# A change to a kernel

A Trainium2 kernel in raw Bass. Each change is traced through the code before it is run; then its result is given, and at the end why.

## The inputs

From the reference program:

~~~python
D_MODEL = 2048
BATCH = 1
SEQ = 256
DEPTH = 2
N_MIXERS = 2
RMS_EPS = 1e-6
LN_EPS = 1e-5
CONV_WIDTH = 31
DA_HEADS = 8
DA_HEAD_DIM = D_MODEL // (2 * DA_HEADS)
DA_V_DIM = 2 * DA_HEAD_DIM
ROPE_THETA = 500000.0
ROT_DIM = DA_HEAD_DIM // 4
Q_BLOCK = 128
D_FF = 5504
FFN_CONV_WIDTH = 3
N_CONF = (DEPTH + 1) // 2
N_ATTN = DEPTH // 2
kernel_name = "hybrid_conformer_diffattn_convffn"
_drawn_inputs = setup_inputs
def setup_inputs(seed: int = 0) -> dict:
    key = jax.random.key(seed)
    ks = jax.random.split(key, 32)
    f32 = jnp.float32
    D, F = D_MODEL, D_FF
    def nrm(k, shape, scale):
        return jax.random.normal(k, shape, f32) * scale
    x = jax.random.normal(ks[0], (BATCH, SEQ, D), f32)
    positions = jnp.broadcast_to(jnp.arange(SEQ, dtype=jnp.int32)[None, :], (BATCH, SEQ))
    return {
        "x": x,
        "positions": positions,
        "norm_mix": 1.0 + nrm(ks[1], (DEPTH, D), 0.01),
        "norm_ffn": 1.0 + nrm(ks[2], (DEPTH, D), 0.01),
        "norm_final": 1.0 + nrm(ks[3], (D,), 0.01),
        "conv_w_in": nrm(ks[4], (N_CONF, D, 2 * D), D ** -0.5),
        "conv_b_in": nrm(ks[5], (N_CONF, 2 * D), 0.01),
        "conv_dw": nrm(ks[6], (N_CONF, CONV_WIDTH, D), CONV_WIDTH ** -0.5),
        "conv_dw_b": nrm(ks[7], (N_CONF, D), 0.01),
        "conv_ln_g": 1.0 + nrm(ks[8], (N_CONF, D), 0.01),
        "conv_ln_b": nrm(ks[9], (N_CONF, D), 0.01),
        "conv_w_out": nrm(ks[10], (N_CONF, D, D), D ** -0.5),
        "conv_b_out": nrm(ks[11], (N_CONF, D), 0.01),
        "attn_w_qkv": nrm(ks[12], (N_ATTN, D, 2 * DA_HEADS * DA_HEAD_DIM * 2 + DA_HEADS * DA_V_DIM), D ** -0.5),
        "attn_lq1": nrm(ks[13], (N_ATTN, DA_HEAD_DIM), 0.1),
        "attn_lk1": nrm(ks[14], (N_ATTN, DA_HEAD_DIM), 0.1),
        "attn_lq2": nrm(ks[15], (N_ATTN, DA_HEAD_DIM), 0.1),
        "attn_lk2": nrm(ks[16], (N_ATTN, DA_HEAD_DIM), 0.1),
        "attn_subln_g": 1.0 + nrm(ks[17], (N_ATTN, DA_V_DIM), 0.01),
        "attn_w_o": nrm(ks[18], (N_ATTN, DA_HEADS * DA_V_DIM, D), (DA_HEADS * DA_V_DIM) ** -0.5),
        "ffn_w_gate": nrm(ks[19], (DEPTH, D, F), D ** -0.5),
        "ffn_w_up": nrm(ks[20], (DEPTH, D, F), D ** -0.5),
        "ffn_dw": nrm(ks[21], (DEPTH, FFN_CONV_WIDTH, F), FFN_CONV_WIDTH ** -0.5),
        "ffn_dw_b": nrm(ks[22], (DEPTH, F), 0.01),
        "ffn_w_down": nrm(ks[23], (DEPTH, F, D), F ** -0.5),
    }
def setup_inputs(seed=0):
    import zlib
    import numpy as np
    out = dict(_drawn_inputs(seed))
    spreads = {}
    factors = {'norm_mix': 5.653,
     'norm_ffn': 6.009,
     'norm_final': 34.613,
     'conv_b_in': 5.719,
     'conv_ln_g': 5.95,
     'conv_ln_b': 5.543,
     'conv_b_out': 9.286,
     'attn_lq1': 64.0,
     'attn_lk1': 51.52,
     'attn_subln_g': 64.0,
     'ffn_dw_b': 8.0,
     'conv_dw_b': 6.0,
     'attn_lq2': 5.556,
     'attn_lk2': 6.058}
    for name, (base, spread) in spreads.items():
        noise = np.random.default_rng([zlib.crc32(name.encode()), seed]).standard_normal(out[name].shape)
        drawn = base * np.exp(spread * noise) if base else spread * noise
        out[name] = __import__('jax').numpy.asarray(drawn.astype(out[name].dtype))
    for name, factor in factors.items():
        out[name] = (out[name] * factor).astype(out[name].dtype)
    return out
~~~

## The kernel

This version passes the check below. Parts that the changes do not touch are left out, as marked.

~~~python
from contextlib import ExitStack
import numpy as np
import concourse.bass as bass
from concourse import mybir
P = 128
F32 = mybir.dt.float32
F32R = mybir.dt.float32r
I32 = mybir.dt.int32
ALU = mybir.AluOpType
ACT = mybir.ActivationFunctionType
AX = mybir.AxisListType
HEADS = 8
# ... lines 13 to 17 left out
STAGES = 4
PIECES = 4
BANKS = 4
BLOCK_TILES = 16
PI_INT = int("3243F6A8885A308D313198A2E03707344A4093822299F31D0082EFA98EC4E6C89", 16)
def two_pi_pieces(scale_log2, count=5, bits=13):
# ... lines 24 to 36 left out
    forward, inverse, kernel = [np.ones(n)], [np.ones(n) / n], [np.ones(n)]
# ... lines 38 to 46 left out
    forward, inverse, kernel = (np.array(m) for m in (forward, inverse, kernel))
# ... lines 48 to 58 left out
        self.engine, self.sem, self.base, self.i, self.per, self.k = engine, sem, 0, 0, 0, 0
# ... lines 60 to 65 left out
    def mark(self, instruction):
        instruction.then_inc(self.sem, 1)
        self.k += 1
        return self.k
    def value(self, k):
        return self.base + self.i * self.per + k
    def wait(self, k=None):
        self.engine.wait_ge(self.sem, self.value(self.k if k is None else k))
def trunk(nc, x_in, positions, norm_mix, norm_ffn, norm_final, conv_w_in, conv_b_in, conv_dw, conv_dw_b,
          conv_ln_g, conv_ln_b, conv_w_out, conv_b_out, attn_w_qkv, attn_lq1, attn_lk1, attn_lq2, attn_lk2,
          attn_subln_g, attn_w_o, ffn_w_gate, ffn_w_up, ffn_dw, ffn_dw_b, ffn_w_down, rope_rows, dft_rows, out):
    _, T, D = x_in.shape
    F = ffn_w_gate.shape[2]
    TAPS = conv_dw.shape[1]
    FTAPS = ffn_dw.shape[1]
    KD, KF, TB = D // P, F // P, T // P
    FPAD = FTAPS - 1
    HALF = (3 * (P + TAPS - 1) // 2 - 1) // 2
    SCALE = float(P) ** -0.5
    ROT = 32
    assert T == 256 and TB == 2 and KD == 16 and D == HEADS * 2 * P and F % P == 0 and KF % 2 == 1
    WIDE = 4 * P
    KB = BLOCK_TILES // 4
    CH = D // WIDE
    ND = (KF + KB - 1) // KB
    NB = {"conv_in": KD // KB, "conv_out": KD // KB, "down0": ND, "v": KD // KB, "wo": KD // KB, "down1": ND}
    B, C = {}, {}
# ... lines 93 to 96 left out
        B[name], C[name] = blocks, units
# ... lines 98 to 106 left out
    def depth(n):
        return KF - KB * (ND - 1) if n in SHORT else KB
    def columns(n):
        return [WIDE * min(KB // 2, depth(n) - h) for h in (0, KB // 2)]
    CONSTS = 6
    CORR, n = {}, 0
# ... lines 113 to 119 stand in the diff
        OPER[name], n = n, n + count
    OPER["end"] = n
    STAT = {name: n for n, name in enumerate(["input", "conv_out", "down0", "wo", "down1"])}
    with ExitStack() as ctx:
        def sb(name, shape, dt=F32, stack=ctx):
            return stack.enter_context(nc.sbuf_tensor("sb_" + name, shape, dt))
        def sem(name):
            return ctx.enter_context(nc.semaphore(name))
        sb("lead", [P, 224])
        stage = sb("stage", [P, STAGES, BLOCK_TILES * P])
# ... lines 130 to 137 left out
        ident = sb("ident", [P, P])
        ones = sb("ones", [P, P])
# ... lines 140 to 146 left out
        corr = sb("corr", [P, BANKS, T])
# ... lines 148 to 152 left out
        par_c = sb("par_c", [P, 2 * KD + 2])
# ... lines 154 to 161 left out
        ln_sum = sb("ln_sum", [P, TB, CH, 6])
        ln_mean = sb("ln_mean", [P, TB, 2])
        ln_root = sb("ln_root", [P, TB])
        sb("edge", [P, 8])
        conv_mem = ExitStack()
        conv_op = sb("conv_op", [P, KD, 2 * T], F32R, stack=conv_mem)
        conv_mem.close()
# ... lines 169 to 192 stand in the diff
        attn_mem = ExitStack()
        heads_op = sb("heads_op", [P, KD, 2 * T], F32R, stack=attn_mem)
        probs_t = sb("probs_t", [P, HEADS, 3 * P], stack=attn_mem)
# ... lines 196 to 212 left out
        o_n = sb("o_n", [P, 2, 2 * T], stack=attn_mem)
        attn_mem.close()
# ... lines 215 to 220 stand in the diff
            sem, ["par_d_loaded", "par_c_loaded", "par_f_loaded", "rope_loaded", "lam_loaded", "stored"])
        hi_ready, lo_ready, pieces_done = map(sem, ["hi_ready", "lo_ready", "pieces_done"])
        evacuated = sem("evacuated")
        corr_ready = sem("corr_ready")
        gate_ready, gate_acted = sem("gate_ready"), sem("gate_acted")
        value_ready, operand_hi, operand_ready = map(sem, ["value_ready", "operand_hi", "operand_ready"])
        squared, sq_ready, root_ready, diag_row_ready, stat_ready, rms_ready = map(
            sem, ["squared", "sq_ready", "root_ready", "diag_row_ready", "stat_ready", "rms_ready"])
        resid_turned = sem("resid_turned")
        bias_loaded, gain_loaded, gained, const_ready = map(sem, ["bias_loaded", "gain_loaded", "gained", "const_ready"])
        consts_ready = sem("consts_ready")
# ... lines 232 to 235 left out
        gate_opened, glu_ready, glu_high, glu_split, forward_done = map(
            sem, ["gate_opened", "glu_ready", "glu_high", "glu_split", "forward_done"])
        prod_ready, prod_high, prod_split, inverse_done, conv_kept = map(
            sem, ["prod_ready", "prod_high", "prod_split", "inverse_done", "conv_kept"])
        ln_ready, ln_rooted, ln_scaled, ln_turned, ln_silu = map(
            sem, ["ln_ready", "ln_rooted", "ln_scaled", "ln_turned", "ln_silu"])
# ... lines 242 to 245 left out
        angle_ready, angle_abs, angle_acted, lam_summed, lam_exped = map(
            sem, ["angle_ready", "angle_abs", "angle_acted", "lam_summed", "lam_exped"])
# ... lines 248 to 255 left out
        w_in_r = rows_of(conv_w_in[0])
# ... lines 257 to 260 left out
        value_t = [t[:, :, :].rearrange("p a t -> p (a t)") for t in (summed, scaled)]
        block = ctx.enter_context(nc.Block())
        @block.sync
        def _(sp):
# ... lines 265 to 283 left out
            def up(base, layer):
                with sp.Fori(0, KF // 2) as i:
                    up_turn(i, base, layer)
                up_turn(KF // 2, base, layer, 1)
            def conv_in_block(at):
                c, j = ORDER["conv_in"][at]
# ... lines 290 to 297 stand in the diff
                    sp.dma_start(in_rows[:, c % 2, n, :], v[:, cols].to_broadcast([P, WIDE])
                                 ).then_inc(in_rows_loaded, 16)
            width = D // X_PARTS
            for h in range(X_PARTS):
                sp.dma_start(resid[:, :, h * width:(h + 1) * width],
# ... lines 303 to 305 left out
            sp.dma_start(rows_t[:, :], conv_dw[0]).then_inc(taps_loaded, 16)
            sp.dma_start(dft_in[:, :, :], dft_rows).then_inc(dft_loaded, 16)
# ... lines 308 to 311 left out
            for v, at in ((conv_ln_g, 0), (conv_ln_b, KD), (attn_subln_g, 2 * KD)):
                v = v[0].rearrange("(c p) -> c p", p=P)
                sp.dma_start(rows_c[at:at + v.shape[0], :], v).then_inc(par_c_loaded, 16)
            for n, v in enumerate((attn_lq1, attn_lq2, attn_lk1, attn_lk2)):
                sp.dma_start(lam_rows[:, n, :], v[0:1, :].to_broadcast([P, P])).then_inc(lam_loaded, 16)
            for layer in range(2):
                sp.dma_start(rows_f[layer * KF:(layer + 1) * KF, 0:FTAPS, :],
                             ffn_dw[layer].rearrange("k (c p) -> c k p", p=P)).then_inc(par_f_loaded, 16)
                sp.dma_start(rows_f[layer * KF:(layer + 1) * KF, FTAPS, :],
# ... lines 321 to 328 stand in the diff
                sp.wait_ge(pieces_done, 2 * B["conv_out"])
                sp.dma_start(bias_rows[:, :], conv_b_out[0:1, :].to_broadcast([P, D])).then_inc(bias_loaded, 16)
            wide("conv_out", w_out_r, load_bias)
# ... lines 332 to 351 left out
        def _(pool):
# ... lines 353 to 389 left out
        def _(act):
            at = 0
            for v in (norm_mix.rearrange("l (c p) -> (l c) p", p=P), norm_ffn.rearrange("l (c p) -> (l c) p", p=P)):
                act.dma_start(rows_d[at:at + v.shape[0], :], v).then_inc(par_d_loaded, 16)
# ... lines 394 to 396 left out
            def warm_up(func, at=0):
                nc.scalar.activation(warm[:, at:at + 1], const[:, 0:1], func)
# ... lines 399 to 405 stand in the diff
                nc.scalar.activation(w_hi[:, (2 * first + h) % PIECES, 0:size],
                                     stage[:, first % STAGES, off:off + size], ACT.Copy).then_inc(hi_ready, 1)
            def copy_corr(i, base_block, block_n, chunk_n, corr_n):
                act.wait_ge(pieces_done, 2 * 4 * i + 2 * (base_block + block_n) + 2)
                nc.scalar.activation(corr[:, chunk_n % BANKS, :], acc[:, chunk_n % BANKS, T:2 * T],
                                     ACT.Copy).then_inc(corr_ready, 1)
            def operand(i, dst, src, scale, oper):
                nc.scalar.activation(dst, src, ACT.Copy, scale=scale).then_inc(operand_hi, 1)
            def squares(n, c, unit0):
                for b in range(TB):
                    act.wait_ge(evacuated, BANKS + unit0 + TB * c + b + 1)
# ... lines 417 to 419 left out
            def rms_root(n):
                act.wait_ge(sq_ready, n + 1)
                nc.scalar.activation(row_scale[:, n, :], sq_sum[:, n, :], ACT.Sqrt, bias=const[:, 0:1],
                                     scale=1.0 / D).then_inc(root_ready, 1)
# ... lines 424 to 433 left out
            def open_gate(c):
                for b in range(TB):
                    act.wait_ge(evacuated, BANKS + 4 * c + b + 1)
                    nc.scalar.activation(gate_t[b], gate_t[b], ACT.Sigmoid).then_inc(gate_opened, 1)
            def glu_hi(c):
# ... lines 439 to 452 stand in the diff
                                     aux[0:HALF, n % BANKS, :], ACT.Copy).then_inc(taps_kept, 1)
            act.wait_ge(par_kept, 1)
# ... lines 455 to 462 left out
            for at in range(len(ORDER["conv_in"]) - 1):
# ... lines 464 to 476 left out
                if at == 7:
                    act.wait_ge(dft_loaded, 16)
# ... lines 479 to 490 stand in the diff
                                         scale=-1.0).then_inc(angle_acted, 1)
                    nc.scalar.activation(sin_t[:, :], sin_t[:, :], ACT.Sin, scale=rope_c[:, 1:2]).then_inc(angle_acted, 1)
            last = CH - 1
            glu_hi(last)
            prod_hi(last, 0)
            prod_hi(last, 1)
            hi(0, (0, B["conv_out"] + 1), 0)
            warm_up(ACT.Sqrt)
            hi(0, (0, B["conv_out"] + 1), 1)
            for b in range(TB):
                act.wait_ge(ln_ready, b + 1)
# ... lines 502 to 528 stand in the diff
                        hi(0, (0, m + 2), 0)
                    if before is not None and gain is not None:
                        norm_hi(n, before, gain)
                    if ahead <= at + 2 and m + 2 < BLOCKS:
                        hi(0, (0, m + 2), 1)
                    if at == CH * NB[name] - 2:
                        warm_up(ACT.Sqrt)
                squares(n, CH - 1, C[name])
                if gain is not None:
                    norm_hi(n, CH - 1, gain)
                rms_root(n)
# ... lines 540 to 542 left out
            def up_turn(i, name, layer, first=None, pairs=2):
                for e in range(pairs):
# ... lines 545 to 555 left out
                    nc.scalar.activation(acted[:, e, :], scaled[:, e, :], ACT.Silu,
                                         bias=par_f[:, layer, bass.ds(FTAPS * KF + f, 1)]).then_inc(gate_acted, 1)
                    copy_corr(i, B[name], 2 * e + 1, C[name] + 2 * e + 1, 0)
                    hi(i, (4, n + 3), 1)
            def up(name, layer, before):
                up_turn(0, name, layer, before)
                warm_up(ACT.Silu)
                with act.Fori(1, KF // 2) as i:
# ... lines 564 to 570 stand in the diff
                for e in range(2):
                    for b in range(TB):
                        if e == 0 and b == 0:
                            act.wait_ge(biased, i)
                        lo, up_ = (0, P) if b == 0 else (P, 3 * P)
                        nc.scalar.activation(expo[:, e, lo:up_], score[:, e, lo:up_], ACT.Exp,
                                             bias=biases[:, 2 * e + b:2 * e + b + 1], scale=SCALE,
# ... lines 578 to 645 left out
        def _(dve):
            own = Steps(dve, dve_step)
            def lo(i, n, h):
                per, first = n
                size, off = columns(first)[h], h * columns(first)[0]
                dve.wait_ge(hi_ready, 2 * per * i + 2 * first + h + 1)
                slot = (2 * first + h) % PIECES
                nc.vector.tensor_tensor(w_lo[:, slot, 0:size], stage[:, first % STAGES, off:off + size],
                                        w_hi[:, slot, 0:size].bitcast(F32), ALU.subtract).then_inc(lo_ready, 1)
# ... lines 655 to 692 left out
            def keep_gate(c):
                dve.wait_ge(in_rows_loaded, 16 * 3 * (c + 1))
                dve.wait_ge(pieces_done, 2 * (8 * c + 4))
                for b in range(TB):
                    nc.vector.scalar_tensor_tensor(out=gate_t[b], in0=acc[:, b, :], scalar=row_scale[:, 0, b:b + 1],
                                                   in1=in_rows[:, c % 2, 0, :], op0=ALU.mult,
                                                   op1=ALU.add).then_inc(evacuated, 1)
            def glu(c):
                dve.wait_ge(pieces_done, 2 * (8 * c + 8))
                for b in range(TB):
# ... lines 703 to 739 stand in the diff
            lo(0, (0, 0), 1)
            lo(0, (0, 1), 0)
            x_lo(1)
            lo(0, (0, 1), 1)
            for at in range(len(ORDER["conv_in"]) - 1):
# ... lines 745 to 751 left out
                    row_scales(STAT["input"], True)
                if j == 4:
# ... lines 754 to 765 stand in the diff
                    nc.vector.tensor_tensor(dft_lo[:, :, :], dft_in[:, 0:6, :], dft_hi[:, :, :].bitcast(F32),
                                            ALU.subtract).then_inc(dft_ready, 1)
                if at == 8:
                    keep(1, par_c[:, :], aux[:, 1, 0:2 * KD + 2])
                    dve.wait_ge(par_turned, 3)
                    for k in range(FTAPS + 1):
                        ins = nc.vector.tensor_copy(par_f[:, :, k * KF:(k + 1) * KF],
                                                    aux[:, 0, k * 2 * KF:(k + 1) * 2 * KF
                                                        ].rearrange("p (l f) -> p l f", l=2))
                    ins.then_inc(par_kept, 1)
# ... lines 776 to 806 stand in the diff
            for q in range(CH):
                for b in range(TB):
                    if q == 0:
                        own.wait(b + 1)
# ... lines 811 to 823 stand in the diff
                    ins = nc.vector.tensor_tensor(resid[:, b, WIDE * c:WIDE * (c + 1)],
                                                  resid[:, b, WIDE * c:WIDE * (c + 1)],
                                                  bias_rows[:, WIDE * c:WIDE * (c + 1)], ALU.add)
                    own.mark(ins)
            def evict(name, c, at):
                dve.wait_ge(pieces_done, 2 * (B[name] + at + 1))
                for b in range(TB):
                    cols = resid[:, b, WIDE * c:WIDE * (c + 1)]
                    unit = C[name] + TB * c + b
                    nc.vector.tensor_tensor(cols, acc[:, unit % BANKS, :], cols, ALU.add).then_inc(evacuated, 1)
# ... lines 834 to 838 left out
            def regain(c):
                dve.wait_ge(gain_loaded, 16)
                dve.wait_ge(squared, TB * (CH * STAT["down1"] + c + 1))
                for b in range(TB):
# ... lines 843 to 855 stand in the diff
                        norm_low(name, before, gain)
                    if at in ends:
                        evict(name, ends[at], at)
                    if ahead <= at + 2 and m + 2 < BLOCKS:
                        lo(0, (0, m + 2), 1)
                    if gain is None and at - 2 in ends:
                        regain(ends[at - 2])
                    if bias and at < CH:
                        add_bias(at)
                        if at == CH - 1:
                            own.wait()
                            own.done()
                row_squares(STAT[name])
                if gain is not None:
                    norm_low(name, CH - 1, gain)
                    row_scales(STAT[name])
# ... lines 872 to 918 left out
            def up(name, layer, before):
# ... lines 920 to 926 left out
                own.done(KF // 2 - 1)
                own.turn(0, steps)
# ... lines 929 to 935 stand in the diff
                own.mark(nc.vector.tensor_copy(table[:, :], rms_t[:, :]))
                own.wait()
                dve.wait_ge(angle_acted, 2)
                own.mark(nc.vector.tensor_tensor(table[0:ROT, :], cos_t[:, :], rms_t[0:ROT, :], ALU.mult))
                own.mark(nc.vector.tensor_tensor(sin_r[:, :], sin_t[:, :], rms_t[0:ROT, :], ALU.mult))
                own.wait()
# ... lines 942 to 1073 left out
        def _(pe):
# ... lines 1075 to 1126 left out
            def turn_resid(name, c):
# ... lines 1128 to 1131 left out
                for f in range(4):
                    k = 4 * c + f
                    for b in range(TB):
                        ins = nc.tensor.transpose(aux[:, f, b * P:(b + 1) * P], resid[:, b, k * P:(k + 1) * P],
                                                  ident[:, :])
                    ins.then_inc(resid_turned, 1)
            def project(name, operand, tiles, arrivals, between=None, turn=True):
                for at, (c, j) in enumerate(ORDER[name]):
                    before = ENDS[name].get(at - 1) if turn else None
                    wide_block(name, at, operand, tiles, arrivals if c == 0 else (),
                               None if before is None else lambda: turn_resid(name, before), between)
            def stat(n):
                pe.wait_ge(diag_row_ready, TB * n)
                for b in range(TB):
                    ins = nc.tensor.matmul(aux[:, 3, T + b * P:T + (b + 1) * P], ones[:, :], diag_row[:, b, :],
                                           start=True, stop=True)
# ... lines 1148 to 1154 stand in the diff
                    if q:
                        pe.wait_ge(operand_ready, OPER["x"] + k + 1 - BANKS)
                    for b in range(TB):
                        ins = nc.tensor.transpose(aux[:, k % BANKS, b * P:(b + 1) * P], resid[:, b, k * P:(k + 1) * P],
                                                  ident[:, :])
                    ins.then_inc(x_turned, 1)
# ... lines 1161 to 1170 left out
            def turn_params():
# ... lines 1172 to 1175 left out
                for k in range(FTAPS + 1):
                    ins = turn_rows(0, k * 2 * KF, rows_f[:, k, :], 2 * KF)
                ins.then_inc(par_turned, 1)
            def triple(out, stationary, moving, begin, end):
                (s_hi, s_lo), (m_hi, m_lo) = stationary, moving
                nc.tensor.matmul(out, s_hi, m_hi, start=begin, stop=False)
                nc.tensor.matmul(out, s_hi, m_lo, start=False, stop=False)
                return nc.tensor.matmul(out, s_lo, m_hi, start=False, stop=end)
            def forward(c):
# ... lines 1185 to 1211 stand in the diff
                    turn_x(at + 1)
            for at in range(len(ORDER["conv_in"])):
                c, j = divmod(at, 8)
                halfway = None
                if 4 <= at < 8:
# ... lines 1217 to 1231 stand in the diff
                        pe.wait_ge(ln_silu, k + 1 - BANKS)
                    for b in range(TB):
# ... lines 1234 to 1240 stand in the diff
                block_mm(0, 4, B[name] + 1, C[name] + 1, normed, halfway=lambda: stat(STAT[before]))
                for j in range(2, 4):
                    block_mm(0, 4, B[name] + j, C[name] + j, normed)
# ... lines 1244 to 1254 left out
            def scores(i):
                pe.wait_ge(qk_ready, 4 * i)
                for e in range(2):
                    nc.tensor.matmul(aux[:, e, 0:P], qk_t[:, e, 0:P], qk_t[:, 2 + e, 0:P], start=True, stop=True)
                    ins = nc.tensor.matmul(aux[:, e, P:3 * P], qk_t[:, e, P:2 * P], qk_t[:, 2 + e, :], start=True,
# ... lines 1260 to 1361 left out
~~~

## The check

Each version is built for the chip and then run in the instruction-level simulator with its race detector on. The run must end, and the outputs must be finite and agree with the reference within bounds. A version can fail by a data race, a semaphore race, a deadlock, NaN or inf, wrong values, a read of memory that it has not written, or a refusal by the build. The simulator fills memory that was never written with NaN and refuses most reads of bytes that still belong to an earlier tile.

## Change 1, to the kernel above

~~~diff
--- before.py
+++ after.py
@@ -113,7 +113,7 @@
     for name, count in [("up0", 2 * KF), ("qk", 2 * KD), ("v", 0), ("up1", 2 * KF)]:
         CORR[name], n = n, n + count
     GATE = {"up0": 0, "up1": KF}
-    BATCH = 2
+    BATCH = 1
     OPER, n = {}, 0
     for name, count in [("x", KD), ("norm", KD // BATCH), ("conv_out", KD), ("up0", KF), ("down0", KD), ("attn", KD),
                         ("wo", KD), ("up1", KF)]:
@@ -169,24 +169,24 @@
         conv_mem = ExitStack()
         glu_op = sb("glu_op", [P, TB, 2, WIDE], F32R, stack=conv_mem)
         prod_op = sb("prod_op", [P, TB, 2, 2, WIDE], F32R, stack=conv_mem)
-        prod = sb("prod", [P, 2, WIDE], stack=conv_mem)
+        prod = sb("prod", [P, TB * 2, WIDE], stack=conv_mem)
         in_rows = sb("in_rows", [P, 2, 3, WIDE], stack=conv_mem)
         tap_rows = sb("tap_rows", [P, 2, D], stack=conv_mem)
         dft_hi = sb("dft_hi", [P, 6, P], F32R, stack=conv_mem)
         dft_lo = sb("dft_lo", [P, 6, P], F32R, stack=conv_mem)
         conv = sb("conv", [P, TB, D], stack=conv_mem)
-        rows_d = sb("rows_d", [4 * KD, P], stack=conv_mem)
         rows_c = sb("rows_c", [2 * KD + 2, P], stack=conv_mem)
         rows_f = sb("rows_f", [2 * KF, FTAPS + 1, P], stack=conv_mem)
         pos_i = sb("pos_i", [ROT, T], I32, stack=conv_mem)
         turns_2pi = sb("turns_2pi", [ROT, T], stack=conv_mem)
-        lam_rows = sb("lam_rows", [P, 4, P], stack=conv_mem)
-        lam_prod = sb("lam_prod", [P, 2, P], stack=conv_mem)
-        lam_sum = sb("lam_sum", [P, 2], stack=conv_mem)
-        lam_exp = sb("lam_exp", [P, 2], stack=conv_mem)
         conv_mem.close()
         start_mem = ExitStack()
-        sb("before_prod_op", [P, TB * 2 * WIDE], stack=start_mem)
+        lam_rows = sb("lam_rows", [P, 4, P], stack=start_mem)
+        lam_prod = sb("lam_prod", [P, 2, P], stack=start_mem)
+        lam_sum = sb("lam_sum", [P, 8], stack=start_mem)
+        lam_exp = sb("lam_exp", [P, 8], stack=start_mem)
+        rows_d = sb("rows_d", [4 * KD, P], stack=start_mem)
+        sb("before_prod_op", [P, TB * 2 * WIDE - 7 * P - 16], stack=start_mem)
         dft_in = sb("dft_in", [P, 8, P], stack=start_mem)
         rows_t = sb("rows_t", [TAPS, D], stack=start_mem)
         start_mem.close()
@@ -215,6 +215,7 @@
         hidden = sb("hidden", [P, KF, 2 * T], F32R)
         acc = ctx.enter_context(nc.psum_tensor("acc", [P, BANKS, 2 * T], F32))
         aux = ctx.enter_context(nc.psum_tensor("aux", [P, 4, 2 * T], F32))
+        first_landed = sem("first_landed")
         landed = [sem(f"landed{s}") for s in range(STAGES)]
         x_loaded = [sem(f"x_loaded{h}") for h in range(X_PARTS)]
         par_d_loaded, par_c_loaded, par_f_loaded, rope_loaded, lam_loaded, stored = map(
@@ -290,8 +291,12 @@
                 first = WIDE * (c // 2) + (0 if c % 2 else D)
                 if at >= STAGES:
                     sp.wait_ge(lo_ready, 2 * (at - STAGES) + 2)
-                sp.dma_start(stage[:, at % STAGES, :].rearrange("p (k n) -> p k n", n=WIDE),
-                             w_in_r[:, KB * j:KB * (j + 1), first:first + WIDE]).then_inc(landed[at % STAGES], 16)
+                dst = stage[:, at % STAGES, :].rearrange("p (k n) -> p k n", n=WIDE)
+                at_half = KB // 2 if at == 0 else 0
+                if at_half:
+                    sp.dma_start(dst[:, 0:at_half, :], w_in_r[:, 0:at_half, first:first + WIDE]).then_inc(first_landed, 16)
+                sp.dma_start(dst[:, at_half:KB, :], w_in_r[:, KB * j + at_half:KB * (j + 1), first:first + WIDE]
+                             ).then_inc(landed[at % STAGES], 16)
             def load_in_rows(c):
                 cols = slice(WIDE * c, WIDE * (c + 1))
                 for n, v in enumerate((conv_b_in[0:1, D:2 * D], conv_b_in[0:1, 0:D], conv_dw_b[0:1, :])):
@@ -321,8 +326,8 @@
                              ffn_dw_b[layer].rearrange("(c p) -> c p", p=P)).then_inc(par_f_loaded, 16)
             for at in range(2 * STAGES, len(ORDER["conv_in"])):
                 conv_in_block(at)
-                if at in (18, 26):
-                    c = 2 + (at - 18) // 8
+                if at in (19, 27):
+                    c = 2 + (at - 19) // 8
                     sp.wait_ge(conv_kept, TB * (c - 1))
                     load_in_rows(c)
             def load_bias():
@@ -399,7 +404,9 @@
             def hi(i, n, h):
                 per, first = n
                 size, off = columns(first)[h], h * columns(first)[0]
-                if h == 0:
+                if first == 0 and h == 0:
+                    act.wait_ge(first_landed, 16)
+                elif h == 0 or first == 0:
                     act.wait_ge(landed[first % STAGES], 16 * (per // STAGES * i + first // STAGES + 1))
                 if 2 * first + h >= PIECES:
                     act.wait_ge(pieces_done, 2 * per * i + 2 * first + h + 1 - PIECES)
@@ -439,14 +446,14 @@
                 for b in range(TB):
                     act.wait_ge(glu_ready, TB * c + b + 1)
                     if c:
-                        act.wait_ge(forward_done, TB * (c - 1) + b + 1)
+                        act.wait_ge(forward_done, 4 * (c - 1) + 2 * b + 2)
                     nc.scalar.activation(glu_op[:, b, 0, :], value_t[b], ACT.Copy).then_inc(glu_high, 1)
             def prod_hi(c, b):
                 if c:
                     act.wait_ge(inverse_done, TB * c)
                 for m in range(2):
                     act.wait_ge(prod_ready, 4 * c + 2 * b + m + 1)
-                    nc.scalar.activation(prod_op[0:HALF, b, m, 0, :], prod[0:HALF, m, :], ACT.Copy).then_inc(prod_high, 1)
+                    nc.scalar.activation(prod_op[0:HALF, b, m, 0, :], prod[0:HALF, 2 * b + m, :], ACT.Copy).then_inc(prod_high, 1)
             def keep_taps(n):
                 act.wait_ge(taps_turned, n + 1)
                 nc.scalar.activation(tap_rows[0:HALF, n % 2, WIDE * (n // 2):WIDE * (n // 2 + 1)],
@@ -479,12 +486,12 @@
                     nc.scalar.activation(dft_hi[:, :, :], dft_in[:, 0:6, :], ACT.Copy).then_inc(dft_high, 1)
                 if c > 0 and j == 0:
                     glu_hi(c - 1)
-                if c > 0 and j in (2, 3):
-                    prod_hi(c - 1, j - 2)
+                if c > 0 and j in (3, 4):
+                    prod_hi(c - 1, j - 3)
                 hi(0, (0, at + 2), 1)
-                if at == 13:
+                if at == 6:
                     act.wait_ge(lam_summed, 1)
-                    nc.scalar.activation(lam_exp[:, :], lam_sum[:, :], ACT.Exp).then_inc(lam_exped, 1)
+                    nc.scalar.activation(lam_exp[:, 0:2], lam_sum[:, 0:2], ACT.Exp).then_inc(lam_exped, 1)
                 if at == 15:
                     act.wait_ge(angle_abs, 1)
                     nc.scalar.activation(cos_t[:, :], cos_t[:, :], ACT.Sin, bias=const[0:ROT, 2:3],
@@ -502,27 +509,28 @@
                 nc.scalar.activation(ln_root[:, b:b + 1], ln_mean[:, b, 1:2], ACT.Sqrt,
                                      bias=const[:, 1:2]).then_inc(ln_rooted, 1)
             warm_up(ACT.Silu, 1)
-            for k in range(KD):
-                act.wait_ge(ln_turned, k + 1)
-                if k >= BANKS:
-                    act.wait_ge(operand_ready, OPER["norm"] + (k - BANKS) // BATCH + 1)
-                nc.scalar.activation(corr[:, k % BANKS, :], aux[:, k % BANKS, 0:T], ACT.Silu,
-                                     bias=par_c[:, KD + k:KD + k + 1], scale=par_c[:, k:k + 1]).then_inc(ln_silu, 1)
-                if k % BATCH == BATCH - 1:
+            def norm_quarter(q):
+                for k in range(4 * q, 4 * q + 4):
+                    act.wait_ge(ln_turned, k + 1)
+                    if k >= BANKS:
+                        act.wait_ge(operand_ready, OPER["norm"] + k - BANKS + 1)
+                    nc.scalar.activation(corr[:, k % BANKS, :], aux[:, k % BANKS, 0:T], ACT.Silu,
+                                         bias=par_c[:, KD + k:KD + k + 1], scale=par_c[:, k:k + 1]).then_inc(ln_silu, 1)
                     act.wait_ge(ln_silu, k + 1)
-                    k0 = k + 1 - BATCH
-                    nc.scalar.activation(conv_op[:, k0:k + 1, 0:T], corr[:, k0 % BANKS:k0 % BANKS + BATCH, :],
-                                         ACT.Copy).then_inc(operand_hi, 1)
+                    nc.scalar.activation(conv_op[:, k, 0:T], corr[:, k % BANKS, :], ACT.Copy).then_inc(operand_hi, 1)
+            norm_quarter(0)
             def norm_hi(n, c, gain):
                 for f in range(4):
                     k = 4 * c + f
                     act.wait_ge(resid_turned, 4 * CH * (n - 1) + k + 1)
                     operand(0, normed[:, k, 0:T], aux[:, f, 0:T], par_d[:, gain * KD + k:gain * KD + k + 1], 0)
-            def project(name, gain, ahead=2):
+            def project(name, gain, ahead=2, norm=None):
                 n, ends = STAT[name], ENDS[name]
                 for at in range(CH * NB[name]):
                     m = B[name] + at
                     before = ends.get(at - 1)
+                    if norm and at % 2 and at < 2 * CH - 1:
+                        norm(at // 2 + 1)
                     if before is not None:
                         squares(n, before, C[name])
                     if ahead <= at + 2 and m + 2 < BLOCKS:
@@ -564,7 +572,7 @@
                     up_turn(i, name, layer)
                 up_turn(KF // 2, name, layer, pairs=1)
                 hidden_high(KF // 2, name, 0)
-            project("conv_out", 2)
+            project("conv_out", 2, norm=norm_quarter)
             up("up0", 0, "conv_out")
             project("down0", 1)
             def exps(i):
@@ -703,37 +711,40 @@
                     nc.vector.scalar_tensor_tensor(out=value_t[b], in0=acc[:, TB + b, :], scalar=row_scale[:, 0, b:b + 1],
                                                    in1=in_rows[:, c % 2, 1, :], op0=ALU.mult,
                                                    op1=ALU.add).then_inc(evacuated, 1)
-                for b in range(TB):
+                    if b:
+                        glu_lo(c, b - 1)
                     dve.wait_ge(evacuated, BANKS + 4 * c + TB + b + 1)
                     dve.wait_ge(gate_opened, TB * c + b + 1)
                     nc.vector.tensor_tensor(value_t[b], value_t[b], gate_t[b], ALU.mult).then_inc(glu_ready, 1)
-            def glu_lo(c):
-                for b in range(TB):
-                    dve.wait_ge(glu_high, TB * c + b + 1)
-                    nc.vector.tensor_tensor(glu_op[:, b, 1, :], value_t[b], glu_op[:, b, 0, :].bitcast(F32),
-                                            ALU.subtract).then_inc(glu_split, 1)
+                glu_lo(c, TB - 1)
+            def glu_lo(c, b):
+                dve.wait_ge(glu_high, TB * c + b + 1)
+                nc.vector.tensor_tensor(glu_op[:, b, 1, :], value_t[b], glu_op[:, b, 0, :].bitcast(F32),
+                                        ALU.subtract).then_inc(glu_split, 1)
             def multiply(c, b):
-                dve.wait_ge(forward_done, TB * c + b + 1)
-                if c or b:
-                    dve.wait_ge(prod_split, 4 * c + 2 * b)
                 for m in range(2):
-                    nc.vector.tensor_tensor(prod[0:HALF, m, :], aux[0:HALF, 2 * b + m, :],
+                    dve.wait_ge(forward_done, 4 * c + 2 * b + m + 1)
+                    if c:
+                        dve.wait_ge(prod_split, 4 * c + 2 * b + m - 3)
+                    nc.vector.tensor_tensor(prod[0:HALF, 2 * b + m, :], aux[0:HALF, 2 * b + m, :],
                                             tap_rows[0:HALF, m, WIDE * c:WIDE * (c + 1)],
                                             ALU.mult).then_inc(prod_ready, 1)
             def prod_lo(c, b):
                 for m in range(2):
                     dve.wait_ge(prod_high, 4 * c + 2 * b + m + 1)
-                    nc.vector.tensor_tensor(prod_op[0:HALF, b, m, 1, :], prod[0:HALF, m, :],
+                    nc.vector.tensor_tensor(prod_op[0:HALF, b, m, 1, :], prod[0:HALF, 2 * b + m, :],
                                             prod_op[0:HALF, b, m, 0, :].bitcast(F32),
                                             ALU.subtract).then_inc(prod_split, 1)
-            def keep_conv(c):
-                for b in range(TB):
-                    dve.wait_ge(inverse_done, TB * c + b + 1)
-                    nc.vector.tensor_tensor(conv[:, b, WIDE * c:WIDE * (c + 1)], aux[:, b, :], in_rows[:, c % 2, 2, :],
-                                            ALU.add).then_inc(conv_kept, 1)
-                for b in range(TB):
-                    dve.wait_ge(conv_kept, TB * c + b + 1)
-                    own.mark(nc.vector.bn_stats(ln_sum[:, b, c, :], conv[:, b, WIDE * c:WIDE * (c + 1)]))
+            def keep_conv(c, b, banks):
+                dve.wait_ge(inverse_done, TB * c + b + 1)
+                nc.vector.tensor_tensor(conv[:, b, WIDE * c:WIDE * (c + 1)], banks[:, b, :], in_rows[:, c % 2, 2, :],
+                                        ALU.add).then_inc(conv_kept, 1)
+                dve.wait_ge(conv_kept, TB * c + b + 1)
+                own.mark(nc.vector.bn_stats(ln_sum[:, b, c, :], conv[:, b, WIDE * c:WIDE * (c + 1)]))
+            def norm_split(k):
+                dve.wait_ge(operand_hi, OPER["norm"] + k + 1)
+                nc.vector.tensor_tensor(conv_op[:, k, T:2 * T], corr[:, k % BANKS, :],
+                                        conv_op[:, k, 0:T].bitcast(F32), ALU.subtract).then_inc(operand_ready, 1)
             own.turn(0, 1 + 3 + TB * CH)
             lo(0, (0, 0), 0)
             x_lo(0)
@@ -754,12 +765,12 @@
                     keep_gate(c)
                 if c > 0 and j == 0:
                     glu(c - 1)
-                    glu_lo(c - 1)
-                if c > 0 and j in (2, 3):
-                    multiply(c - 1, j - 2)
-                    prod_lo(c - 1, j - 2)
-                if c > 0 and j == 5:
-                    keep_conv(c - 1)
+                if c > 0 and j in (3, 4):
+                    multiply(c - 1, j - 3)
+                    prod_lo(c - 1, j - 3)
+                if 0 < c < CH - 1 and j == 6:
+                    for b in range(TB):
+                        keep_conv(c - 1, b, aux)
                 lo(0, (0, at + 2), 1)
                 if at == 7:
                     dve.wait_ge(dft_high, 1)
@@ -776,31 +787,33 @@
                     dve.wait_ge(par_kept, 3)
                     own.mark(nc.vector.tensor_scalar(subln[:, :], par_c[:, 2 * KD:2 * KD + 2], 1.0 - LAMBDA_INIT, None,
                                                      ALU.mult))
-                if at == 12:
+                if at == 6:
                     dve.wait_ge(lam_loaded, 64)
                     own.mark(nc.vector.tensor_tensor(lam_prod[:, :, :], lam_rows[:, 0:2, :], lam_rows[:, 2:4, :], ALU.mult))
                     own.wait()
-                    nc.vector.tensor_reduce(lam_sum[:, :], lam_prod[:, :, :], AX.X, ALU.add).then_inc(lam_summed, 1)
-                if at == 14:
+                    nc.vector.tensor_reduce(lam_sum[:, 0:2], lam_prod[:, :, :], AX.X, ALU.add).then_inc(lam_summed, 1)
+                if at == 7:
                     dve.wait_ge(lam_exped, 1)
                     own.mark(nc.vector.tensor_tensor(lam_neg[:, :], lam_exp[:, 1:2], lam_exp[:, 0:1], ALU.subtract))
                     own.wait()
                     own.mark(nc.vector.tensor_scalar(lam_neg[:, :], lam_neg[:, :], LAMBDA_INIT, None, ALU.subtract))
+                if at == 14:
                     dve.wait_ge(angle_ready, 1)
                     nc.vector.tensor_tensor(cos_t[:, :], cos_t[:, :], sin_t[:, :], ALU.max).then_inc(angle_abs, 1)
             last = CH - 1
             glu(last)
-            glu_lo(last)
             for b in range(TB):
                 multiply(last, b)
                 prod_lo(last, b)
+            for b in range(TB):
+                keep_conv(last - 1, b, acc)
             lo(0, (0, B["conv_out"] + 1), 0)
-            keep_conv(last)
-            own.wait()
+            for b in range(TB):
+                keep_conv(last, b, aux)
+                own.wait()
+                nc.vector.bn_aggr(ln_mean[:, b, :], ln_sum[:, b, :, :]).then_inc(ln_ready, 1)
             own.done()
             own.turn(0, TB)
-            for b in range(TB):
-                nc.vector.bn_aggr(ln_mean[:, b, :], ln_sum[:, b, :, :]).then_inc(ln_ready, 1)
             for b in range(TB):
                 dve.wait_ge(ln_rooted, b + 1)
                 own.mark(nc.vector.reciprocal(ln_root[:, b:b + 1], ln_root[:, b:b + 1]))
@@ -811,13 +824,16 @@
                     cols = conv[:, b, WIDE * q:WIDE * (q + 1)]
                     nc.vector.tensor_scalar(cols, cols, ln_mean[:, b, 0:1], ln_root[:, b:b + 1], ALU.subtract,
                                             ALU.mult).then_inc(ln_scaled, 1)
+                if q == 1:
+                    for k in range(2):
+                        norm_split(k)
+                    lo(0, (0, B["conv_out"] + 1), 1)
             own.done()
-            lo(0, (0, B["conv_out"] + 1), 1)
-            for n in range(KD // BATCH):
-                dve.wait_ge(operand_hi, OPER["norm"] + n + 1)
-                k0 = BATCH * n
-                nc.vector.tensor_tensor(conv_op[:, k0:k0 + BATCH, T:2 * T], corr[:, k0 % BANKS:k0 % BANKS + BATCH, :],
-                                        conv_op[:, k0:k0 + BATCH, 0:T].bitcast(F32), ALU.subtract).then_inc(operand_ready, 1)
+            for k in range(2, 4):
+                norm_split(k)
+            def norm_quarter(q):
+                for k in range(4 * q, 4 * q + 4):
+                    norm_split(k)
             def add_bias(c):
                 dve.wait_ge(bias_loaded, 16)
                 for b in range(TB):
@@ -843,13 +859,15 @@
                     cols = resid[:, b, WIDE * c:WIDE * (c + 1)]
                     nc.vector.tensor_tensor(cols, cols, gain_rows[:, WIDE * c:WIDE * (c + 1)],
                                             ALU.mult).then_inc(gained, 1)
-            def project(name, gain, bias=False, ahead=2):
+            def project(name, gain, bias=False, ahead=2, norm=None):
                 ends = ENDS[name]
                 if bias:
                     own.turn(0, TB * CH)
                 for at in range(CH * NB[name]):
                     m = B[name] + at
                     before = ends.get(at - 1)
+                    if norm and at % 2 and at < 2 * CH - 1:
+                        norm(at // 2 + 1)
                     if ahead <= at + 2 and m + 2 < BLOCKS:
                         lo(0, (0, m + 2), 0)
                     if before is not None and gain is not None:
@@ -929,7 +947,7 @@
                 up_turn(KF // 2, name, layer, pairs=1)
                 own.done()
                 hidden_low(KF // 2, name, 0)
-            project("conv_out", 2, True)
+            project("conv_out", 2, True, norm=norm_quarter)
             up("up0", 0, "conv_out")
             project("down0", 1)
             def tables():
@@ -1148,7 +1166,11 @@
                 ins.then_inc(stat_ready, 1)
             def turn_rows(bank, at, src, rows):
                 return nc.tensor.transpose(aux[:, bank, at:at + rows], src, ident[0:rows, 0:rows])
+            def keep_clock(out, count):
+                for _ in range(count):
+                    nc.tensor.matmul(out, ones[:, :], ident[:, :], start=True, stop=True)
             pe.wait_ge(consts_ready, CONSTS)
+            keep_clock(acc[:, 3, 0:P], 18)
             def turn_x(q):
                 pe.wait_ge(x_loaded[q], 16)
                 for k in range(4 * q, 4 * q + 4):
@@ -1185,27 +1207,27 @@
                 if c == 0:
                     pe.wait_ge(dft_ready, 1)
                     pe.wait_ge(par_kept, 3)
-                else:
+                elif c < CH - 1:
                     pe.wait_ge(conv_kept, TB * c)
                 for b in range(TB):
                     pe.wait_ge(glu_split, TB * c + b + 1)
                     for m in range(2):
-                        ins = triple(aux[0:HALF, 2 * b + m, :], (dft_hi[:, m, 0:HALF], dft_lo[:, m, 0:HALF]),
-                                     (glu_op[:, b, 0, :], glu_op[:, b, 1, :]), True, True)
-                    ins.then_inc(forward_done, 1)
-            def inverse(c):
-                for b in range(TB):
-                    pe.wait_ge(prod_split, 4 * c + 2 * b + 2)
+                        triple(aux[0:HALF, 2 * b + m, :], (dft_hi[:, m, 0:HALF], dft_lo[:, m, 0:HALF]),
+                               (glu_op[:, b, 0, :], glu_op[:, b, 1, :]), True, True).then_inc(forward_done, 1)
+            def inverse(c, banks):
+                for b in range(TB):
                     for source in range(b + 1):
                         for m in range(2):
                             at = 2 + 2 * (b - source) + m
-                            ins = triple(aux[:, b, :], (dft_hi[0:HALF, at, :], dft_lo[0:HALF, at, :]),
+                            pe.wait_ge(prod_split, 4 * c + 2 * source + m + 1)
+                            ins = triple(banks[:, b, :], (dft_hi[0:HALF, at, :], dft_lo[0:HALF, at, :]),
                                          (prod_op[0:HALF, source, m, 0, :], prod_op[0:HALF, source, m, 1, :]),
                                          source == 0 and m == 0, source == b and m == 1)
                     ins.then_inc(inverse_done, 1)
             pe.wait_ge(par_d_loaded, 16 * 2)
             nc.tensor.transpose(acc[:, 0, 0:4 * KD], rows_d[:, :], ident[0:4 * KD, 0:4 * KD]).then_inc(par_turned, 1)
             turn_x(0)
+            keep_clock(acc[:, 3, 0:P], 8)
             pe.wait_ge(par_kept, 1)
             def start_x(at, k):
                 if at < X_PARTS - 1 and k == 3:
@@ -1217,15 +1239,18 @@
                     halfway = lambda: (turn_taps(2 * (at - 4)), turn_taps(2 * (at - 4) + 1))
                 elif at == 8:
                     halfway = turn_params
-                elif c > 0 and j == 1:
+                elif c > 0 and j == 2:
                     halfway = lambda: forward(c - 1)
-                elif c > 0 and j == 4:
-                    halfway = lambda: inverse(c - 1)
+                elif 0 < c < CH - 1 and j == 5:
+                    halfway = lambda: inverse(c - 1, aux)
                 wide_block("conv_in", at, normed, KD, [(k, OPER["x"] + k + 1) for k in range(KD)] if at < 4 else (),
                            halfway, start_x)
+            pe.wait_ge(evacuated, BANKS + C["conv_out"] - TB)
+            inverse(CH - 2, acc)
             forward(CH - 1)
-            inverse(CH - 1)
-            for q in range(CH):
+            inverse(CH - 1, aux)
+            keep_clock(aux[:, 3, 0:P], 16)
+            def turn_norm(q):
                 pe.wait_ge(ln_scaled, TB * (q + 1))
                 for k in range(4 * q, 4 * q + 4):
                     if q:
@@ -1234,7 +1259,11 @@
                         ins = nc.tensor.transpose(aux[:, k % BANKS, b * P:(b + 1) * P], conv[:, b, k * P:(k + 1) * P],
                                                   ident[:, :])
                     ins.then_inc(ln_turned, 1)
-            project("conv_out", conv_op, KD, [(k, OPER["norm"] + k // BATCH + 1) for k in range(0, KD, BATCH)])
+            def next_norm(at, k):
+                if at % 2 == 1 and at < 2 * CH - 1 and k == 1:
+                    turn_norm(at // 2 + 1)
+            turn_norm(0)
+            project("conv_out", conv_op, KD, [(k, OPER["norm"] + k + 1) for k in range(KD)], next_norm)
             def up(name, before):
                 arrivals = [(0, OPER[name] - 4)] + [(KD - 4 + f, OPER[name] - 3 + f) for f in range(4)]
                 block_mm(0, 4, B[name], C[name], normed, arrivals, lambda: turn_resid(before, CH - 1))
~~~

### Trace

1. Hunks in order.
   - `BATCH` goes to 1, which resizes `OPER["norm"]` to 16.
   - `prod` gets four slots. `rows_d` and the `lam_*` tensors move to `start_mem`, at the bytes of `glu_op`.
   - New semaphore `first_landed`; weight block 0 loads in two halves. `load_in_rows` moves to blocks 19 and 27.
   - `hi` waits differently for block 0.
   - `glu_hi` and `prod_hi` get new counts and slots, and `prod_hi` moves to j 3, 4. The lambda exp moves to `at == 6`.
   - Norm operands go one k at a time, in quarters, inside `project`.
   - DVE: `glu_lo` is interleaved. `multiply`, `keep_conv`, lambda, `bn_aggr` and `norm_split` are reordered.
   - PE: `keep_clock`, `forward_done` per m, `inverse(c, banks)` with c=2 in `acc`, and `turn_norm` inside conv_out blocks.

2. Layout. The new `start_mem` prefix in floats is 512 + 256 + 8 + 8 + 128 = 912, and 2048 - 7*128 - 16 = 1136, sum 2048. `dft_in` therefore still starts at byte 8192, inside `prod_op`. `conv_op` is 32768 B. From the same base, `glu_op` 8192, `prod_op` 16384 and `prod` 8192 fill exactly that, so `in_rows` is now clear of it. conv_mem now totals 88576 B. The old total was 88064 B plus the two small `lam` tensors, so growth is under 512 B. `hidden` at the same base is 88064 B. The persistent sizes are partly left out, so no total can be formed.

3. Do the moved start tensors survive until their last read? `glu_op[:, 0, 0, :]` (bytes 0 to 2047, `lam_rows`) is first written by `glu_hi(0)` at block 8, after `glu_ready` 1. DVE read `lam_rows` at `at == 6`, marked that instruction and passed `own.wait()` before issuing that increment. Bytes 2048 to 4095 (`lam_prod`, sums, `rows_d`) are first written by `glu_lo(0, 0)`.
   - `lam_prod` is read before `lam_summed`, which ACT awaits before `lam_exped`, which DVE awaits at 7.
   - `lam_exp` is read by the marked subtract followed by `own.wait()`.
   - `rows_d` is read by the transpose that raises `par_turned`; parameters reach `par_kept` long before.

   All are ordered.

4. Can lambda at 6 stall? DVE has already done `lo(8)`, which needs block 8. SP issues block 8 after the four `lam_rows` DMAs, so the wait for 64 is only a latency. ACT exps after `hi(8, 1)`, before its iteration 7. Marks in the turn are 3 lambda, 1 subln and 8 `bn_stats`, which is 12 = 1+3+TB*CH.

5. Block 0. The first DMA fills k rows 0 and 1, which is 1024 floats, exactly `columns(0)[0]`; it raises `first_landed`. The other half raises `landed[0]` by 16. `hi` h=0 waits for the former and h=1 takes `elif h == 0 or first == 0`, `landed[0] >= 16`. Block 4 waits 32 on `landed[0]`, and it was issued after `lo_ready` 2, so no mixed increments meet a wait.

6. `in_rows`. The load for c=2 (slot 0) waits for `conv_kept` 2, raised in DVE iteration 14, and SP stands after block 19. The c=3 load waits for 4, raised in iteration 22, and SP is at 27. `keep_gate(2)` in iteration 20 and `keep_gate(3)` in 28 need blocks no later than those. Slot 0 row 2 is read late by `keep_conv(2, ...)`, but nothing reloads it.

7. GLU. For b=1, DVE evacuates value 1, then `glu_lo(c, 0)` waits for `glu_high`, which ACT gives after `glu_ready` for b=0, already issued. `glu_hi(c)` waits for `forward_done` 4(c-1)+2b+2, the second m of the same b in the previous chunk. For c=3, b=1 that is 12, given by `forward(2)` at block 26.

8. Products. Slot 2b+m of chunk c waits for `prod_split` 4c+2b+m-3, which is the same slot's split one chunk earlier: c=1, b=0, m=0 gives 1, and c=3, b=1, m=1 gives 12. `multiply` reads aux bank 2b+m after its own `forward_done`, while PE writes a later bank. `prod_hi(3, 0)` waits for `inverse_done` 6, which PE raises before `forward(3)`.

9. Does `inverse` overwrite an aux bank still being read? b=0 writes bank 0 after `prod_split` 4c+1, and that split follows the bank 0 read through prod_ready and prod_high. b=1 writes bank 1 after 4c+2 was met. DVE may then be in banks 2 and 3, and the Trainium skill's PSUM page makes a collision a matter of bank and quadrant. Clean.

10. Chunk 2 goes to `acc` banks 0 and 1. Conv_in has 16 units if `C["conv_out"]` is 16, so the wait is `evacuated` 4+16-2 = 18 = BANKS+4*3+2, both `keep_gate(3)` reads, in DVE iteration 28. DVE meanwhile reads banks 2 and 3 for `glu(3)`. `forward(3)` skips `conv_kept`. Its aux banks last held `forward(2)`, read before `prod_split` 12, which `inverse(2)` awaited. Conv_out reuses acc bank 0 only after `turn_norm(0)` waited for `ln_scaled` 2, which comes after both acc reads on DVE, closed by `conv_kept`.

11. Post-loop order. ACT: `glu_hi(3)`, `prod_hi(3, *)`, `hi` of block 33. DVE: glu, products, `keep_conv(2, acc)`, `lo(33, 0)`, `keep_conv(3)`. PE: inverse 2, forward 3, inverse 3. `hi(33, 1)` needs pieces 64, which exist. `bn_aggr` follows `own.wait()` covering every mark for its b. No cycle appears.

12. `keep_clock` uses fp32 `ones` and `ident` after `consts_ready`. The last call writes aux bank 3, whose DVE read precedes `prod_split` 16, awaited in `inverse(3)`. The first two write acc bank 3 before any conv_in unit there. Who raises the initial four `evacuated` counts is left out. If that engine touches acc bank 3, these matmuls would race it; nothing printed shows it.

13. Norm counts. Each k raises `operand_hi` and `operand_ready` once. `corr` slot k%4 waits for `operand_ready` norm+k-3, the split of k-4. The transpose into aux bank k%4 waits for `ln_silu` k-3. In DVE q==1, `norm_split(0)` and `(1)` need `turn_norm(0)`, which needs only q=0 scaled.

14. Quarters in conv_out: `turn_norm` 1, 2, 3 sit in blocks at 1, 3, 5 at k==1. A sequential ORDER would demand tiles 8 to 11 at block 2 before block 3 turns them, a hang. A paired order (0,0), (1,0), (0,1), (1,1) fits exactly: quarter q is needed at 2q. The ORDER lines are left out. The four acc banks, the `ENDS` maps and `arrivals if c == 0` suit pairs.
    - With pairs, block 1: PE has weights 33 and turns quarter 1. ACT does silu after its `hi(34)`, which needed only pieces 66. DVE splits, and block 2 starts.
    - Block 5 turns quarter 3. The first chunk ends at 6, so `norm_hi` for chunk 0 comes at 7, after norm k=15. Operand counts stay in order.
    - `turn_resid` at 7 follows the arrival of k=15 at block 6, so aux is free.

    `start_x` uses k==3 for blocks 0, 1 and 2, so k is local and k==1 is reached.

15. Correction to step 12's scope: the middle `keep_clock` of 8 follows `turn_x(0)` and uses acc bank 3, while the parameter copy reads acc bank 0. The banks differ.

16. Weighing: no fault is found in the printed lines. What stays open is the left-out ORDER, the space growth of under 512 B, and the origin of the initial `evacuated` counts. The riskiest new access is `inverse(CH - 2, acc)`, closed by `pe.wait_ge(evacuated, BANKS + C["conv_out"] - TB)` before it and by `ln_scaled` after it. The forecast is that the version passes.

Verdict before the run: it passes the check (chance of passing: 82 in 100).

### Result

The version passed the check. It also gave the right result on a Trainium2 chip.

## Why change 1 passed

A near version deadlocked:

~~~text
DeadlockException: Deadlock detected!
simulate(): machine quiescent with 17 timeline(s) still parked — deadlock:
  core 0 I-1026: parked on SemWait { wait: SyncWait { sync_type: semaphore, id: 160, ant_name: Some("ln_turned"), wait_mode: sem_ge_imm, wait_value: Some(9), wait_reg: None }, receive_overhead_ns: 4 }
  core 0 I-10510: parked on SemWait { wait: SyncWait { sync_type: semaphore, id: 96, ant_name: Some("barrier_Pool_Activation_PE_DVE_SP_gather"), wait_mode: sem_ge_imm, wait_value: Some(4), wait_reg: None }, receive_overhead_ns: 8 }
[cut]
~~~

From that version to this one:

~~~diff
--- before.py
+++ after.py
@@ -510,12 +510,14 @@
                                      bias=const[:, 1:2]).then_inc(ln_rooted, 1)
             warm_up(ACT.Silu, 1)
-            for k in range(KD):
-                act.wait_ge(ln_turned, k + 1)
-                if k >= BANKS:
-                    act.wait_ge(operand_ready, OPER["norm"] + k - BANKS + 1)
-                nc.scalar.activation(corr[:, k % BANKS, :], aux[:, k % BANKS, 0:T], ACT.Silu,
-                                     bias=par_c[:, KD + k:KD + k + 1], scale=par_c[:, k:k + 1]).then_inc(ln_silu, 1)
-                act.wait_ge(ln_silu, k + 1)
-                nc.scalar.activation(conv_op[:, k, 0:T], corr[:, k % BANKS, :], ACT.Copy).then_inc(operand_hi, 1)
+            def norm_quarter(q):
+                for k in range(4 * q, 4 * q + 4):
+                    act.wait_ge(ln_turned, k + 1)
+                    if k >= BANKS:
+                        act.wait_ge(operand_ready, OPER["norm"] + k - BANKS + 1)
+                    nc.scalar.activation(corr[:, k % BANKS, :], aux[:, k % BANKS, 0:T], ACT.Silu,
+                                         bias=par_c[:, KD + k:KD + k + 1], scale=par_c[:, k:k + 1]).then_inc(ln_silu, 1)
+                    act.wait_ge(ln_silu, k + 1)
+                    nc.scalar.activation(conv_op[:, k, 0:T], corr[:, k % BANKS, :], ACT.Copy).then_inc(operand_hi, 1)
+            norm_quarter(0)
             def norm_hi(n, c, gain):
                 for f in range(4):
@@ -523,9 +525,11 @@
                     act.wait_ge(resid_turned, 4 * CH * (n - 1) + k + 1)
                     operand(0, normed[:, k, 0:T], aux[:, f, 0:T], par_d[:, gain * KD + k:gain * KD + k + 1], 0)
-            def project(name, gain, ahead=2):
+            def project(name, gain, ahead=2, norm=None):
                 n, ends = STAT[name], ENDS[name]
                 for at in range(CH * NB[name]):
                     m = B[name] + at
                     before = ends.get(at - 1)
+                    if norm and at % 2 and at < 2 * CH - 1:
+                        norm(at // 2 + 1)
                     if before is not None:
                         squares(n, before, C[name])
@@ -569,5 +573,5 @@
                 up_turn(KF // 2, name, layer, pairs=1)
                 hidden_high(KF // 2, name, 0)
-            project("conv_out", 2)
+            project("conv_out", 2, norm=norm_quarter)
             up("up0", 0, "conv_out")
             project("down0", 1)
@@ -826,6 +830,9 @@
                     lo(0, (0, B["conv_out"] + 1), 1)
             own.done()
-            for k in range(2, KD):
+            for k in range(2, 4):
                 norm_split(k)
+            def norm_quarter(q):
+                for k in range(4 * q, 4 * q + 4):
+                    norm_split(k)
             def add_bias(c):
                 dve.wait_ge(bias_loaded, 16)
@@ -853,5 +860,5 @@
                     nc.vector.tensor_tensor(cols, cols, gain_rows[:, WIDE * c:WIDE * (c + 1)],
                                             ALU.mult).then_inc(gained, 1)
-            def project(name, gain, bias=False, ahead=2):
+            def project(name, gain, bias=False, ahead=2, norm=None):
                 ends = ENDS[name]
                 if bias:
@@ -860,4 +867,6 @@
                     m = B[name] + at
                     before = ends.get(at - 1)
+                    if norm and at % 2 and at < 2 * CH - 1:
+                        norm(at // 2 + 1)
                     if ahead <= at + 2 and m + 2 < BLOCKS:
                         lo(0, (0, m + 2), 0)
@@ -939,5 +948,5 @@
                 own.done()
                 hidden_low(KF // 2, name, 0)
-            project("conv_out", 2, True)
+            project("conv_out", 2, True, norm=norm_quarter)
             up("up0", 0, "conv_out")
             project("down0", 1)
~~~

The easiest place to break is the order between the norm work and the weight split for conv_out. PE turns quarter 2 (k = 8 to 11) only inside block 3, through `next_norm`, after block 2. Block 2 needs weight block `B["conv_out"] + 2`, whose `hi` and `lo` are issued in `project` at `at == 0`.

The near version ran all sixteen k on ACT before `project`, and DVE ran `for k in range(2, KD)` likewise. Only the first two conv_out blocks were split by then. PE could turn quarters 0 and 1, so `ln_turned` reached 8. ACT then waited for k = 8, the printed `ln_turned` wait for 9, with the next block's `hi` behind it in program order. PE's partner wait is not in the cut message. Likely it is for block 2's pieces; that wait line is left out.

Here `if norm and at % 2 and at < 2 * CH - 1: norm(at // 2 + 1)` stands in both ACT's and DVE's `project`. Quarter 2 comes at `at == 3`, after iteration 1 has issued block 3's pieces and iteration 0 block 2's. PE can then reach `turn_norm(2)`. The rule comes from the code: each engine's stream is in program order, so a wait must not stand before the work that its producer needs.

The trace in hindsight. The forecast was right. Step 14 decided it: it places ACT's silu after `hi(34)` and recounts correctly (2*34 + 1 + 1 - 4 = 66). It tested a hang only through `ORDER`, though, and did not ask what happens if the norm loop stands before `hi(34)`, which is what the near run shows. Step 16 ranked `inverse(CH - 2, acc)` as the riskiest access, while the near version broke at the quarter interleave.

Step 14 rested on a guess at the left-out `ORDER`, and steps 2 and 12 on left-out sizes and on the source of the first four `evacuated` counts. The pass settles that the build found space, that the block order meets the quarters, and that the simulator saw no race from `keep_clock`. The chip run separately gave the right result.

To carry over. When one engine's work is moved inside a later loop, check on every other engine that waits for it whether the wait stands before instructions which that loop needs for its next turns, here the weight splits two blocks ahead.
